# A change to a kernel

A Trainium2 kernel in Tile. Each change is traced through the code before it is run; then its result is given, and at the end why.

## The inputs

From the reference program:

~~~python
D_MODEL = 1024
BATCH = 1
SEQ = 1024
DEPTH = 1
D_MIX = D_MODEL
D_POOL = D_MIX // 2
POOL_WINDOWS = (2, 4, 8, 16)
N_POOL_GROUPS = len(POOL_WINDOWS)
POOL_GROUP = D_POOL // N_POOL_GROUPS
HEAD_DIM = 64
D_ATTN = D_MIX - D_POOL
N_HEADS = D_ATTN // HEAD_DIM
N_KV_HEADS = 2
GQA_GROUP = N_HEADS // N_KV_HEADS
D_KV = N_KV_HEADS * HEAD_DIM
WINDOW = 128
BLOCK = 128
IN_WIDTHS = (D_POOL, D_POOL, D_ATTN, D_KV, D_KV, D_ATTN)
D_IN = sum(IN_WIDTHS)
EPS = 1e-6
NEG_INF = -1e30
kernel_name = "hybrid_pool_swa_sink_parallel_heads"
_drawn_inputs = setup_inputs
def setup_inputs(seed: int = 0) -> dict:
    key = jax.random.key(seed)
    ks = jax.random.split(key, 9)
    x = jax.random.normal(ks[0], (BATCH, SEQ, D_MODEL), jnp.float32)
    w_in = jax.random.normal(ks[1], (DEPTH, D_MODEL, D_IN), jnp.float32) * D_MODEL ** -0.5
    pool_w = jax.random.normal(ks[2], (DEPTH, N_POOL_GROUPS, POOL_GROUP, POOL_GROUP), jnp.float32) * POOL_GROUP ** -0.5
    pool_scale = 1.0 + 0.1 * jax.random.normal(ks[3], (DEPTH, D_POOL), jnp.float32)
    attn_sinks = 0.5 * jax.random.normal(ks[4], (DEPTH, N_HEADS), jnp.float32)
    w_out = jax.random.normal(ks[5], (DEPTH, D_MIX, D_MODEL), jnp.float32) * D_MIX ** -0.5
    norm_pre = 1.0 + 0.1 * jax.random.normal(ks[6], (DEPTH, D_MODEL), jnp.float32)
    norm_post = 1.0 + 0.1 * jax.random.normal(ks[7], (DEPTH, D_MODEL), jnp.float32)
    return {"x": x, "w_in": w_in, "pool_w": pool_w, "pool_scale": pool_scale,
            "attn_sinks": attn_sinks, "w_out": w_out, "norm_pre": norm_pre, "norm_post": norm_post}
def setup_inputs(seed=0):
    import zlib
    import numpy as np
    out = dict(_drawn_inputs(seed))
    spreads = {}
    factors = {'attn_sinks': 5.971}
    for name, (base, spread) in spreads.items():
        noise = np.random.default_rng([zlib.crc32(name.encode()), seed]).standard_normal(out[name].shape)
        drawn = base * np.exp(spread * noise) if base else spread * noise
        out[name] = __import__('jax').numpy.asarray(drawn.astype(out[name].dtype))
    for name, factor in factors.items():
        out[name] = (out[name] * factor).astype(out[name].dtype)
    return out
~~~

## The kernel

This version passes the check below.

~~~python
from contextlib import ExitStack
from itertools import chain
import concourse.bass as bass
import concourse.tile as tile
from concourse import mybir
from concourse._compat import with_exitstack
from concourse.masks import make_identity
F16 = mybir.dt.float16
F32 = mybir.dt.float32
BF16 = mybir.dt.bfloat16
I32 = mybir.dt.int32
U16 = mybir.dt.uint16
AF = mybir.ActivationFunctionType
ALU = mybir.AluOpType
ENG = mybir.EngineType
AX = mybir.AxisListType
PSUM = bass.MemoryType.PSUM
P = 128
S = 1024
D = 1024
KT = D // P
NB = S // P
HD = 64
EPS = 1e-6
NEG = -1e30
WINDOWS = (2, 4, 8, 16)
PAD = 8
EXP_MASK = 0x7F800000
@with_exitstack
def trunk(ctx: ExitStack, tc, x, w_in, pool_w, pool_scale, attn_sinks, w_out, norm_pre, norm_post, out):
    nc = tc.nc
    x = x[0]
    out = out[0]
    w_in = w_in[0].rearrange("(kt p) n -> p kt n", p=P)
    w_out = w_out[0]
    const = ctx.enter_context(tc.tile_pool(name="const", bufs=1))
    big = ctx.enter_context(tc.tile_pool(name="big", bufs=1))
    wst = ctx.enter_context(tc.tile_pool(name="wst", bufs=3))
    t4 = ctx.enter_context(tc.tile_pool(name="t4", bufs=6))
    small = ctx.enter_context(tc.tile_pool(name="small", bufs=4))
    att = tc.alloc_tile_pool(name="att", bufs=1)
    ps_acc = ctx.enter_context(tc.tile_pool(name="ps_acc", bufs=3, space=PSUM))
    ps_sc = ctx.enter_context(tc.tile_pool(name="ps_sc", bufs=2, space=PSUM))
    ps_tr = ctx.enter_context(tc.tile_pool(name="ps_tr", bufs=2, space=PSUM))
    ps_pv = ctx.enter_context(tc.tile_pool(name="ps_pv", bufs=1, space=PSUM))
    def col(name, bufs=None):
        return small.tile([P, 1], F32, tag=name, name=name, bufs=bufs)
    def work(name, n=S):
        t = t4.tile([P, PAD + S], F32, tag="t4", name=name)
        return t[:, :n]
    def half_of(half):
        return slice(half * 512, (half + 1) * 512)
    def block_of(n):
        return slice(n * P, (n + 1) * P)
    def pow2_of(absmax, p, s, e=14):
        nc.vector.tensor_scalar(
            p.bitcast(I32), absmax.bitcast(I32), EXP_MASK, None, op0=ALU.bitwise_and
        )
        nc.vector.tensor_scalar(p, p, 2.0**-40, 2.0**-e, op0=ALU.max, op1=ALU.mult)
        nc.vector.reciprocal(s, p)
    def all_max(m):
        a = col("amall")
        nc.gpsimd.partition_all_reduce(a, m, P, bass.bass_isa.ReduceOp.max)
        return a
    def absmax(src, m=None):
        axis = AX.X if len(src.shape) == 2 else AX.XY
        m = col("am") if m is None else m
        nc.vector.tensor_reduce(m, src, axis=axis, op=ALU.max, apply_absolute_value=True)
        return m
    def abssum(src, junk):
        m = col("as")
        nc.scalar.activation(junk.bitcast(BF16), src, AF.Abs, accum_out=m)
        return m
    def split(src, s, hi, lo):
        nc.scalar.activation(hi, src, AF.Copy, scale=s)
        nc.vector.scalar_tensor_tensor(lo, src, s, hi, op0=ALU.mult, op1=ALU.subtract)
    x_tiles = {}
    def load_x(tt):
        t = work(f"x{tt}")
        nc.sync.dma_start(t, x[block_of(tt), :])
        x_tiles[tt] = t
    def cols_of(kind, c):
        if kind == "u":
            return [(c * P, P)]
        if kind == "pg":
            return [(512 + c * P, P)]
        if kind == "q":
            return [(1024 + c * HD, HD), (1024 + 256 + c * HD, HD)]
        if kind == "k":
            return [(1536, P)]
        if kind == "v":
            return [(1664, P)]
        return [(1792 + c * HD, HD), (1792 + 256 + c * HD, HD)]
    raws = {}
    def load_w(ch, t=None):
        if t is None:
            t = wst.tile([P, KT, P], F32, tag="wraw", name="wraw", bufs=2)
        else:
            t = t.rearrange("p (kt n) -> p kt n", n=P)
        o = 0
        for c0, n in cols_of(*ch):
            nc.sync.dma_start(t[:, :, o : o + n], w_in[:, :, c0 : c0 + n])
            o += n
        raws[ch] = t
    order = (
        [("v", 0), ("k", 0)]
        + [("q", c) for c in range(4)]
        + [("u", c) for c in range(4)]
        + [("pg", c) for c in range(4)]
        + [("ag", c) for c in range(4)]
    )
    load_x(0)
    load_w(order[0])
    gk = const.tile([P, KT], F32, name="gk")
    nc.scalar.dma_start(gk, norm_pre[0].rearrange("(kt p) -> p kt", p=P))
    load_x(1)
    load_x(2)
    load_w(order[1])
    load_x(3)
    gkmax = const.tile([P, 1], F32, name="gkmax")
    nc.vector.tensor_reduce(gkmax, gk, axis=AX.X, op=ALU.max, apply_absolute_value=True)
    ident = const.tile([P, P], F32, name="ident")
    make_identity(nc, ident)
    warm = const.tile([P, 512], F16, name="warm")
    nc.vector.memset(warm, 0.0)
    def warm_up(n):
        t = ps_pv.tile([P, 512], F32, tag="pv", name="warmed")
        for _ in range(n):
            nc.tensor.matmul(t, warm[:, :P], warm, start=True, stop=True)
    mhalf = const.tile([P, 1], F32, name="mhalf")
    nc.gpsimd.memset(mhalf, -0.5)
    hT = big.tile([P, 2, KT, S], F16, tag="hT", name="hT")
    cat = big.tile([P, KT, S], F32, name="cat")
    kst = att.tile([P, 2, 2, S], F16, name="kst")
    qst = att.tile([P, 8, S], F16, name="qst")
    wo = big.tile([P, 2, KT, D], F16, name="wo")
    vst = att.tile([P, 2, NB, P], F16, name="vst")
    whl = {}
    wp = {}
    def bound_w(ch, w=None):
        raw = raws[ch]
        if w is None:
            w = wst.tile([P, 2, KT, P], F16, tag="whl", name="whl")
        whl[ch] = w
        m = absmax(raw) if ch[0] in ('k',) else abssum(raw, w[:, 0])
        b = col("wb")
        nc.vector.tensor_tensor(b, m, gkmax, op=ALU.mult)
        return b
    def gain_w(ch, dst, eng, k0, k1):
        r = raws[ch][:, k0:k1, :]
        g = gk[:, k0:k1].unsqueeze(2).broadcast_to(list(r.shape))
        eng.tensor_tensor(dst[:, k0:k1, :], r, g, op=ALU.mult)
    def scale_w(ch, a, e=14):
        p = col("wp", bufs=8)
        s = col("ws")
        pow2_of(a, p, s, e)
        wp[ch] = p
        return s
    def split_w(ch, s):
        split(raws.pop(ch), s, whl[ch][:, 0], whl[ch][:, 1])
    def prep_w(ch):
        b = bound_w(ch)
        gain_w(ch, raws[ch], nc.gpsimd, 0, KT)
        split_w(ch, scale_w(ch, all_max(b)))
    def unscale(ch):
        u = col("wu", bufs=4)
        nc.vector.tensor_scalar(u, wp[ch], 2.0**-9, None, op0=ALU.mult)
        return u
    rstds = {}
    h_tiles = {}
    def norm_scan(tt):
        junk = t4.tile([P, 1024], BF16, tag="gt", name="junk", bufs=2)
        ss = col("ss")
        nc.scalar.activation(junk, x_tiles[tt], AF.Square, accum_out=ss)
        ms = col("ms")
        nc.vector.tensor_scalar(
            ms, ss, 2.0**-18 / D, 2.0**-18 * EPS, op0=ALU.mult, op1=ALU.add
        )
        rstd = col("rstd")
        nc.gpsimd.tensor_tensor(rstd, ms, mhalf, op=ALU.pow)
        rstds[tt] = rstd
    def norm_scale(tt):
        h = work(f"h{tt}")
        xt, rstd = x_tiles.pop(tt), rstds.pop(tt)
        a, b = half_of(0), half_of(1)
        nc.vector.tensor_scalar(h[:, a], xt[:, a], rstd, None, op0=ALU.mult)
        nc.gpsimd.tensor_tensor(h[:, b], xt[:, b], rstd.broadcast_to([P, 512]), op=ALU.mult)
        h_tiles[tt] = h
    def norm_dma(tt):
        xt, rstd = x_tiles.pop(tt), rstds.pop(tt)
        t = t4.tile([P, 2 * (PAD + S)], F16, tag="t4", name=f"hl{tt}")
        hl = t[:, : 2 * S].rearrange("p (a d) -> p a d", a=2)
        split(xt, rstd, hl[:, 0], hl[:, 1])
        nc.sync.dma_start_transpose(
            hT[:, :, :, block_of(tt)].rearrange("p a k t -> p (a k) t"), t[:, : 2 * S]
        )
    def norm_flip(tt, b):
        pool, tag = ((ps_tr, "tr"), (ps_sc, "sc"))[b]
        tp = pool.tile([P, 512], F32, tag=tag, name="tp")
        for i in range(4):
            nc.tensor.transpose(tp[:, block_of(i)], h_tiles[tt][:, block_of(4 * b + i)], ident)
        tv = tp.rearrange("p (i t) -> p i t", t=P)
        ks = slice(4 * b, 4 * b + 4)
        hi = hT[:, 0, ks, block_of(tt)]
        nc.scalar.copy(hi, tv)
        nc.vector.tensor_tensor(hT[:, 1, ks, block_of(tt)], tv, hi, op=ALU.subtract)
    PASSES = ((0, 0), (0, 1), (1, 0))
    DOWN = 2.0**-19
    def v_tile(tt):
        w = whl[("v", 0)]
        pv = ps_acc.tile([P, 512], F32, tag="acc", name="pv")
        n = 0
        for a, b in PASSES:
            for k in range(KT):
                nc.tensor.matmul(
                    pv[:, :P], hT[:, b, k, block_of(tt)], w[:, a, k, :],
                    start=n == 0, stop=n == 3 * KT - 1,
                )
                n += 1
        split(pv[:, :P], DOWN, vst[:, 0, tt, :], vst[:, 1, tt, :])
    def proj(ch, half):
        w = whl[ch]
        acc = ps_acc.tile([P, 512], F32, tag="acc", name="acc")
        n = 0
        for k in range(KT):
            for a, b in PASSES:
                nc.tensor.matmul(
                    acc, w[:, a, k, :], hT[:, b, k, half_of(half)],
                    start=n == 0, stop=n == 3 * KT - 1,
                )
                n += 1
        return acc
    halves = (slice(0, HD), slice(HD, P))
    def finish_k(acc, half):
        hs = half_of(half)
        for kv in range(2):
            own, other = halves[kv], halves[1 - kv]
            split(acc[own], DOWN, kst[own, 0, kv, hs], kst[own, 1, kv, hs])
            for part in range(2):
                nc.vector.tensor_copy(kst[other, part, kv, hs], kst[own, part, kv, hs])
    def finish_q(c, acc, half):
        hs = half_of(half)
        for kv in range(2):
            own, other = halves[kv], halves[1 - kv]
            split(acc[own], DOWN, qst[own, 2 * c + kv, hs], qst[other, 2 * c + kv, hs])
    vo = const.tile([P, 1], F32, name="vo")
    ku = const.tile([P, 1], F32, name="ku")
    qu = const.tile([P, 4], F32, name="qu")
    def scale_v():
        nc.vector.tensor_scalar(vo, wp[("v", 0)], 2.0**-2, None, op0=ALU.mult)
    def scale_k():
        nc.vector.tensor_scalar(ku, wp[("k", 0)], 2.0**20 * HD**-0.5, None, op0=ALU.mult)
    def scale_q(c):
        nc.vector.tensor_scalar(qu[:, c : c + 1], wp[("q", c)], ku, None, op0=ALU.mult)
    KH = KT // 2
    tsum = wo.rearrange("p a k d -> p (a k d)").rearrange(
        "p (i a k t) -> p i a k t", i=4, a=2, k=KH
    )
    def part_of_cat(r0, i=2):
        t = cat[:, r0 : r0 + 2, :].rearrange("p r t -> p (r t)").bitcast(F16)
        return t.rearrange("p (i a k t) -> p i a k t", i=i, a=2, t=P)
    def right_sums(t, ha1, ha2, hb1, hb2, engines=(nc.vector,) * 4):
        t1, t2, t3, t4_ = t
        e1, e2, e3, e4 = engines
        e1.tensor_tensor(t1, ha2, ha1, op=ALU.subtract)
        e3.tensor_tensor(t3, hb2, ha2, op=ALU.subtract)
        e2.tensor_tensor(t2, hb2, t1, op=ALU.subtract)
        e4.tensor_tensor(t4_, hb1, t2, op=ALU.subtract)
    def token_sums(n):
        right_sums(
            [tsum[:, i, :, :, block_of(n)] for i in range(4)],
            *(
                hT[:, :, kh * KH : (kh + 1) * KH, th * 512 + n * P : th * 512 + (n + 1) * P]
                for kh in range(2) for th in range(2)
            ),
        )
    def left_sums(w, s):
        s1, s2, s3, s4 = (s[:, i] for i in range(4))
        w1a, w1b, w2a, w2b = (c[:, :, kh * KH : (kh + 1) * KH] for c in w for kh in range(2))
        nc.vector.tensor_tensor(s1, w2a, w2b, op=ALU.add)
        nc.vector.tensor_tensor(s2, s1, w1a, op=ALU.subtract)
        nc.vector.tensor_tensor(s3, w1a, w2a, op=ALU.subtract)
        nc.vector.tensor_tensor(s4, w1b, s2, op=ALU.subtract)
    def operands(w, s, right, t):
        def wk(c, kh):
            return lambda a, k: w[c][:, a, kh * KH + k, :]
        def sk(i):
            return lambda a, k: s[:, i, a, k, :]
        def hk(kh, th):
            return lambda a, k: right[:, a, kh * KH + k, half_of(th)]
        def tk(i):
            return lambda a, k: t[:, i, a, k, :]
        def high(c, th):
            return [(w[c][:, 0, k, :], right[:, 0, k, half_of(th)]) for k in range(KT)]
        def cross(left, right):
            return [(left(a, k), right(1 - a, k)) for a in range(2) for k in range(KH)]
        return wk, sk, hk, tk, high, cross
    def products(acc, pairs):
        for i, (a, b) in enumerate(pairs):
            nc.tensor.matmul(acc, a, b, start=i == 0, stop=i == len(pairs) - 1)
    def scale_pair(chs, bounds):
        b = col("wb")
        nc.vector.tensor_tensor(b, *bounds, op=ALU.max)
        s = scale_w(chs[0], all_max(b), 12)
        wp[chs[1]] = wp[chs[0]]
        return s
    def prep_pair(chs, w):
        bounds = [bound_w(ch, t) for ch, t in zip(chs, w)]
        for ch in chs:
            gain_w(ch, raws[ch], nc.gpsimd, 0, KT)
        s = scale_pair(chs, bounds)
        for ch in chs:
            split_w(ch, s)
    def pair(w, s, y, scale, pushes=()):
        wk, sk, hk, tk, high, cross = operands(w, s, hT, tsum)
        n = [0]
        def mm(pairs):
            if n[0] in pushes:
                push_attention()
            pool, tag = ((ps_acc, "acc"), (ps_tr, "tr"))[n[0] % 2]
            n[0] += 1
            acc = pool.tile([P, 512], F32, tag=tag, name="pacc")
            products(acc, pairs)
            return acc
        def copy(dst, acc):
            nc.scalar.activation(dst, acc, AF.Copy, scale=scale)
        def add(dst, acc, src):
            nc.vector.scalar_tensor_tensor(dst, acc, scale, src, op0=ALU.mult, op1=ALU.add)
        y11, y12, y21, y22 = (c[:, half_of(th)] for c in y for th in range(2))
        copy(y12, mm(cross(wk(0, 0), hk(0, 0))))
        add(y11, mm(high(0, 0) + cross(wk(0, 1), hk(1, 0))), y12)
        copy(y22, mm(high(1, 1)))
        copy(y21, mm(high(1, 0) + cross(wk(1, 1), tk(3))))
        add(y12, mm(cross(sk(1), tk(1))), y12)
        v_ = t4.tile([P, 512], F32, tag="gt", name="v", bufs=2)
        add(v_, mm(cross(sk(2), tk(2))), y12)
        nc.gpsimd.tensor_tensor(y21, y21, v_, op=ALU.add)
        nc.gpsimd.tensor_tensor(y22, y22, v_, op=ALU.add)
        p5 = t4.tile([P, 512], F32, tag="gt", name="p5", bufs=2)
        copy(p5, mm(cross(sk(0), tk(0))))
        nc.gpsimd.tensor_tensor(y12, y12, p5, op=ALU.add)
        nc.gpsimd.tensor_tensor(y22, y22, p5, op=ALU.add)
        add(y12, mm(high(0, 1) + cross(sk(3), hk(1, 1))), y12)
    sinks = const.tile([P, 8], F32, name="sinks")
    nsinks = const.tile([P, 8], F32, name="nsinks")
    pscale = const.tile([P, 4], F32, name="pscale")
    pw = const.tile([P, 4, P], F32, name="pw")
    post = const.tile([P, D], F32, name="post")
    early = const.tile([P, 1], F32, name="early")
    scales = const.tile([P, NB // 2], F32, name="scales")
    eps_of = const.tile([P, NB // 2, 2], F32, name="eps_of")
    bias = const.tile([P, 8, P], BF16, name="bias")
    bias0 = const.tile([P, 8, P], BF16, name="bias0")
    own_key = const.tile([P, 2, P], BF16, name="own_key")
    invc = const.tile([P, 16], F32, name="invc")
    sinks_r = const.tile([P, 8], F32, name="sinks_r")
    def load_constants():
        nc.sync.dma_start(sinks_r, attn_sinks[0:1, :].partition_broadcast(P))
        nc.sync.dma_start(pscale, pool_scale[0].rearrange("(g p) -> p g", p=P))
        nc.sync.dma_start(pw, pool_w[0].rearrange("g c d -> c g d"))
        nc.sync.dma_start(post, norm_post[0:1, :].partition_broadcast(P))
    def constants():
        nc.gpsimd.tensor_copy(
            sinks.rearrange("p (c kv) -> p c kv", kv=2),
            sinks_r.rearrange("p (kv c) -> p c kv", kv=2),
        )
        nc.gpsimd.tensor_scalar(nsinks, sinks, -1.0, 0.0, op0=ALU.mult, op1=ALU.add)
        cnt = const.tile([P, 16], F32, name="cnt")
        nc.gpsimd.iota(
            cnt, [[1, 16]], base=1, channel_multiplier=0, allow_small_or_imprecise_dtypes=True
        )
        nc.vector.reciprocal(invc, cnt)
        nc.gpsimd.memset(own_key, 1.0)
        nc.gpsimd.affine_select(
            own_key, own_key, pattern=[[0, 2], [-1, P]], compare_op=ALU.is_ge, fill=0.0,
            base=0, channel_multiplier=1,
        )
        near = work("near", P)
        far = work("far", P)
        for t, base in ((near, 0), (far, P)):
            nc.gpsimd.iota(
                t, [[-1, P]], base=base, channel_multiplier=1,
                allow_small_or_imprecise_dtypes=True,
            )
        nc.vector.copy_predicated(far, own_key[:, 0, :].bitcast(U16), near)
        for j in range(8):
            h = j // 2 + 4 * (j % 2)
            nc.gpsimd.tensor_scalar(
                bias[:, j, :], far, -(2.0 ** -(h + 1)), 0.0, op0=ALU.mult, op1=ALU.add
            )
        nc.gpsimd.affine_select(
            bias0, bias, pattern=[[0, 8], [-1, P]], compare_op=ALU.is_ge, fill=NEG,
            base=0, channel_multiplier=1,
        )
    att_s = {}
    def scores(n):
        st = att.tile([P, 8, P], F32, tag="st", name="st", bufs=2)
        for c in range(4):
            sc = ps_sc.tile([P, 2, 2, P], F32, tag="sc", name="sc")
            k0 = 0 if n else 1
            for kv in range(2):
                for part in range(2):
                    nc.tensor.matmul(
                        sc[:, kv, k0:, :], qst[:, 2 * c + kv, block_of(n)],
                        kst[:, part, kv, (n - 1 + k0) * P : (n + 1) * P],
                        start=part == 0, stop=part == 1,
                    )
            if n:
                nc.vector.copy_predicated(
                    sc[:, :, 0, :], own_key.bitcast(U16), sc[:, :, 1, :]
                )
            nc.vector.scalar_tensor_tensor(
                st[:, 2 * c : 2 * c + 2, :], sc[:, :, k0, :], qu[:, c : c + 1],
                (bias if n else bias0)[:, 2 * c : 2 * c + 2, :], op0=ALU.mult, op1=ALU.add,
            )
        negm = small.tile([P, 8], F32, tag="negm", name="negm")
        nc.vector.tensor_reduce(negm, st, axis=AX.X, op=ALU.max, negate=True)
        nc.vector.tensor_tensor(negm, negm, nsinks, op=ALU.min)
        sums = small.tile([P, 8], F32, tag="sums", name="sums")
        for j in range(8):
            nc.scalar.activation(
                st[:, j, :], st[:, j, :], AF.Exp, bias=negm[:, j : j + 1],
                accum_out=sums[:, j : j + 1],
            )
        es = small.tile([P, 8], F32, tag="es", name="es")
        nc.vector.tensor_tensor(es, sinks, negm, op=ALU.add)
        nc.scalar.activation(es, es, AF.Exp)
        nc.vector.tensor_tensor(sums, sums, es, op=ALU.add)
        r = small.tile([P, 8], F32, tag="r", name="r")
        nc.vector.reciprocal(r, sums)
        nc.gpsimd.tensor_tensor(st, st, r.unsqueeze(2).broadcast_to([P, 8, P]), op=ALU.mult)
        att_s[n] = st
    att_p = {}
    def transposes(n):
        st = att_s.pop(n)
        ph = att.tile([P, 2, 8, P], F16, tag="ph", name="ph")
        split(st, 4096.0, ph[:, 0], ph[:, 1])
        full = att.tile([P, 2, 8, P], F16, tag="full", name="full")
        nc.sync.dma_start_transpose(
            full.rearrange("p a j t -> p (a j) t"), ph.rearrange("p a j s -> p (a j s)")
        )
        if n == 0:
            att_p[n] = [(0, full)]
            return
        own = att.tile([P, 2, 8, P], F16, tag="own", name="own")
        f, o = (t.rearrange("p a j t -> p (a j) t") for t in (full, own))
        nc.gpsimd.affine_select(
            o, f, pattern=[[0, 16], [1, P]], compare_op=ALU.is_ge, fill=0.0,
            base=0, channel_multiplier=-1,
        )
        nc.gpsimd.affine_select(
            f, f, pattern=[[0, 16], [-1, P]], compare_op=ALU.is_ge, fill=0.0,
            base=-1, channel_multiplier=1,
        )
        att_p[n] = [(n, own), (n - 1, full)]
    def pv_mm(n):
        parts = att_p.pop(n)
        pv = ps_pv.tile([P, 512], F32, tag="pv", name="pvo")
        total = 3 * len(parts)
        i = 0
        for tt, t in parts:
            for a, b in PASSES:
                for kv in range(2):
                    nc.tensor.matmul(
                        pv[kv * HD : (kv + 1) * HD, :],
                        vst[:, a, tt, kv * HD : (kv + 1) * HD], t[:, b, kv::2, :],
                        start=i == 0, stop=i == total - 1,
                    )
                i += 1
        nc.scalar.activation(
            cat[:, 4:8, block_of(n)], pv.rearrange("p (c t) -> p c t", t=P), AF.Copy, scale=vo
        )
    def pool_windows(g, ug):
        w = WINDOWS[g]
        cur = ug
        d = 1
        while d < w:
            nxt = work("win", PAD + S)
            if 2 * d < w:
                nc.gpsimd.memset(nxt[:, :PAD], 0.0)
            eng = nc.vector if g >= 2 else nc.gpsimd
            eng.tensor_tensor(
                nxt[:, PAD:], cur[:, PAD:], cur[:, PAD - d : PAD - d + S], op=ALU.add
            )
            cur = nxt
            d *= 2
        res = work("pooled")
        nc.vector.scalar_tensor_tensor(
            res, cur[:, PAD:], 1.0 / w, ug[:, PAD:], op0=ALU.mult, op1=ALU.subtract
        )
        first = slice(PAD, PAD + w - 1)
        nc.gpsimd.tensor_tensor(cur[:, first], cur[:, first], invc[:, : w - 1], op=ALU.mult)
        nc.gpsimd.tensor_tensor(res[:, : w - 1], cur[:, first], ug[:, first], op=ALU.subtract)
        return res
    def pool_mm(g, res):
        for half in range(2):
            acc = ps_acc.tile([P, 512], F32, tag="acc", name="pacc")
            nc.tensor.matmul(acc, pw[:, g, :], res[:, half_of(half)], start=True, stop=True)
            nc.scalar.activation(
                cat[:, g, half_of(half)], acc, AF.Copy, scale=pscale[:, g : g + 1]
            )
    krow = const.tile([P, KT], F32, name="krow")
    def prep_wo(k):
        raw = work(f"wo{k}")
        if k < 4:
            nc.sync.dma_start(raw, w_out[block_of(k), :])
        else:
            for kv in range(2):
                r0 = 512 + (k - 4 + 4 * kv) * HD
                nc.sync.dma_start(raw[kv * HD : (kv + 1) * HD, :], w_out[r0 : r0 + HD, :])
        s = col("wos")
        m = absmax(raw) if k < 4 else abssum(raw, wo[:, 0, k, :])
        pow2_of(m, krow[:, k : k + 1], s, 12)
        split(raw, s, wo[:, 0, k, :], wo[:, 1, k, :])
    late = {}
    def close_attention():
        att.release()
        lp = ctx.enter_context(tc.tile_pool(name="late", bufs=1, reuse_waits="tile"))
        late["t"] = lp.tile([P, 4, 2, KH, 512], F16, name="wt")
        late["pool"] = lp
    def wo_sums(k):
        right_sums(
            [late["t"][:, i, :, k, :] for i in range(4)],
            *(wo[:, :, kh * KH + k, half_of(th)] for kh in range(2) for th in range(2)),
            engines=(nc.vector, nc.vector, nc.vector, nc.gpsimd),
        )
    out_in = {}
    def pair_of(j):
        return cat[:, :, 2 * j * P : 2 * (j + 1) * P]
    def early_max():
        absmax(pair_of(0)[:, : KT - 1], early)
    def scale_out(j):
        cs = pair_of(j)
        if j == 0:
            m = absmax(cs[:, KT - 1, :])
            nc.vector.tensor_tensor(m, m, early, op=ALU.max)
        else:
            m = absmax(cs)
        s, eps = scales[:, j : j + 1], eps_of[:, j, :]
        pow2_of(all_max(m), col("cp"), s, 12)
        for b in range(2):
            nc.vector.tensor_scalar(eps[:, b : b + 1], s, s, EPS, op0=ALU.mult, op1=ALU.mult)
    def two_prep(j):
        xr = [work(f"xr{2 * j + b}") for b in range(2)]
        for b in range(2):
            nc.sync.dma_start(xr[b], x[block_of(2 * j + b), :])
        cs = pair_of(j)
        if j % 2 == 0:
            c = late["pool"].tile([P, 2, KT, 2 * P], F16, tag="c", name="c")
            sm = late["pool"].tile([P, 4, 2, KH, P], F16, tag="s", name="sm")
        else:
            both = big.tile([P, 2, 2 * KT * P * 2], F16, tag="hT", name="both")
            c = both[:, 0].rearrange("p (a k t) -> p a k t", a=2, k=KT)
            sm = both[:, 1].rearrange("p (i a k t) -> p i a k t", i=4, a=2, k=KH)
        w = [c[:, :, :, block_of(b)] for b in range(2)]
        s, eps = scales[:, j : j + 1], [eps_of[:, j, b : b + 1] for b in range(2)]
        for b in range(2):
            nc.scalar.activation(w[b][:, 0], cs[:, :, block_of(b)], AF.Copy, scale=s)
        out_in[j] = (xr, eps, w, sm)
        yield
        if 2 <= j + 1 < NB // 2:
            scale_out(j + 1)
            yield
        nc.vector.scalar_tensor_tensor(
            c[:, 1], cs, s, c[:, 0], op0=ALU.mult, op1=ALU.subtract
        )
        yield
        left_sums(w, sm)
        yield
    def two_mm(j, nxt):
        xr, eps, w, sm = out_in.pop(j)
        wk, sk, hk, tk, high, cross = operands(w, sm, wo, late["t"])
        def step():
            next(nxt, None)
        def mm(pool, tag, pairs):
            acc = pool.tile([P, 512], F32, tag=tag, name="y")
            products(acc, pairs)
            return acc
        last = j == NB // 2 - 1
        o = [work(f"o{2 * j + b}") for b in range(2)]
        if last:
            yp = late["pool"].tile([P, 2, D], F32, tag="c", name="yp")
        halves_of = [[o[blk][:, half_of(nh)] for nh in range(2)] for blk in range(2)]
        (y11, y12), (y21, y22) = halves_of
        squares, factors = ([], []), {}
        def square(src, blk):
            junk = wst.tile([P, 512], BF16, tag="whl", name="junk")
            q = col("yss")
            nc.scalar.activation(junk, src, AF.Square, accum_out=q)
            squares[blk].append(q)
        def factor(blk):
            for q in squares[blk]:
                nc.vector.scalar_tensor_tensor(
                    eps[blk], q, 1.0 / D, eps[blk], op0=ALU.mult, op1=ALU.add
                )
            factors[blk] = col("yf")
            nc.gpsimd.tensor_tensor(factors[blk], eps[blk], mhalf, op=ALU.pow)
        def finish(blk):
            f = factors[blk]
            for nh in range(2):
                hs = half_of(nh)
                y = halves_of[blk][nh]
                rows = xr[blk][:, hs]
                if last:
                    nc.vector.scalar_tensor_tensor(
                        y, yp[:, blk, hs], f, rows, op0=ALU.mult, op1=ALU.add
                    )
                else:
                    nc.vector.scalar_tensor_tensor(
                        y, y, f, post[:, hs], op0=ALU.mult, op1=ALU.mult
                    )
                    nc.gpsimd.tensor_tensor(y, y, rows, op=ALU.add)
                q = nc.scalar if last and nh == 1 else nc.sync
                q.dma_start(out[block_of(2 * j + blk), hs], y)
        def close(blk, nh, acc):
            y = halves_of[blk][nh]
            add(y, acc, y)
            square(y, blk)
            if last:
                hs = half_of(nh)
                nc.vector.tensor_tensor(yp[:, blk, hs], y, post[:, hs], op=ALU.mult)
        def add(dst, acc, src):
            nc.vector.tensor_tensor(dst, acc, src, op=ALU.add)
        def make_y11():
            return mm(ps_acc, "acc", high(0, 0) + cross(wk(0, 1), hk(1, 0)))
        step()
        a22 = mm(ps_pv, "pv", high(1, 1))
        a11 = None if last else make_y11()
        nc.scalar.copy(y11, mm(ps_acc, "acc", cross(wk(0, 0), hk(0, 0))))
        a6 = mm(ps_acc, "acc", cross(sk(1), tk(1)))
        add(y12, a6, y11)
        step()
        if not last:
            close(0, 0, a11)
        add(y21, mm(ps_tr, "tr", cross(sk(2), tk(2))), y12)
        step()
        nc.scalar.copy(y22, mm(ps_sc, "sc", cross(sk(0), tk(0))))
        eng = nc.vector if last else nc.gpsimd
        eng.tensor_tensor(y12, y12, y22, op=ALU.add)
        eng.tensor_tensor(y22, y22, y21, op=ALU.add)
        step()
        a12 = mm(ps_sc, "sc", high(0, 1) + cross(sk(3), hk(1, 1)))
        close(1, 1, a22)
        close(0, 1, a12)
        if not last:
            factor(0)
            finish(0)
        step()
        a21 = mm(ps_tr, "tr", high(1, 0) + cross(wk(1, 1), tk(3)))
        close(1, 0, a21)
        if last:
            a11 = make_y11()
        factor(1)
        finish(1)
        if last:
            close(0, 0, a11)
            factor(0)
            finish(0)
    v, k = order[:2]
    parts = [part_of_cat(r) for r in (0, 4, 0)]
    sums = [part_of_cat(r, 4) for r in (2, 6, 2, 2)]
    with tc.manual_schedule(engines={ENG.PE, ENG.Activation, ENG.DVE, ENG.Pool, ENG.SP}):
        norm_scan(0)
        norm_scale(0)
        bv = bound_w(v)
        gained = work("gained").rearrange("p (kt n) -> p kt n", n=P)
        gain_w(v, gained, nc.vector, 0, 4)
        av = all_max(bv)
        gain_w(v, gained, nc.gpsimd, 4, KT)
        raws[v] = gained
        sv = scale_w(v, av)
        norm_flip(0, 0)
        norm_flip(0, 1)
        warm_up(10)
        split_w(v, sv)
        norm_scan(1)
        norm_scale(1)
        norm_scan(2)
        flips, ahead = 6, 5
        for tt in range(1, NB):
            if tt + 3 < NB:
                load_x(tt + 3)
            if tt + 2 < NB:
                norm_scan(tt + 2)
            if tt + 1 < NB:
                (norm_scale if tt + 1 < flips else norm_dma)(tt + 1)
            if tt < flips:
                norm_flip(tt, 0)
                norm_flip(tt, 1)
            if tt == 1:
                bk = bound_w(k)
                gain_w(k, raws[k], nc.gpsimd, 0, 4)
            if tt == 2:
                gain_w(k, raws[k], nc.gpsimd, 4, KT)
                ak = all_max(bk)
            if tt == 3:
                sk = scale_w(k, ak)
            if tt == 4:
                split_w(k, sk)
                for j, ch in enumerate(order[2:4]):
                    load_w(ch, cat[:, 4 + j, :])
            if tt == 6:
                bq = [bound_w(ch, parts[0][:, j]) for j, ch in enumerate(order[2:4])]
                for ch in order[2:4]:
                    gain_w(ch, raws[ch], nc.gpsimd, 0, KT)
            if tt <= ahead:
                v_tile(tt - 1)
            if tt == 7:
                ka = proj(k, 0)
                for t in range(ahead, NB):
                    v_tile(t)
                sq = scale_pair(order[2:4], bq)
                for ch in order[2:4]:
                    split_w(ch, sq)
                load_constants()
                scale_k()
                finish_k(ka, 0)
    constants()
    scale_v()
    ATT = [0, 1, 3, 4, 6, 7, 9, 10, 12, 13]
    nblk = [0]
    def push_attention():
        n = nblk[0]
        if n < NB:
            scores(n)
        if 1 <= n <= NB:
            transposes(n - 1)
        if 2 <= n <= NB + 1:
            pv_mm(n - 2)
        nblk[0] += 1
    for n in range(4):
        token_sums(n)
    finish_k(proj(k, 1), 1)
    pooled = []
    for p in range(4):
        chs = order[2 + 2 * p : 4 + 2 * p]
        nxt = order[4 + 2 * p : 6 + 2 * p]
        if p < 3:
            w = parts[p]
            w = [w[:, 0], w[:, 1]]
        else:
            w = [whl[ch] for ch in chs]
        left_sums(w, sums[p])
        for ch in nxt:
            load_w(ch)
        if p < 2:
            prep_pair(nxt, [parts[p + 1][:, j] for j in range(2)])
        elif p == 2:
            prep_pair(nxt, [None, None])
        else:
            prep_w(nxt[0])
        if p < 2:
            for _, c in chs:
                scale_q(c)
            y = [work("yq") for _ in chs]
            pair(w, sums[p], y, 1.0)
            for (_, c), t in zip(chs, y):
                for half in range(2):
                    finish_q(c, t[:, half_of(half)], half)
        else:
            wu = unscale(chs[0])
            ug = [work("ug", PAD + S) for _ in chs]
            for t in ug:
                nc.gpsimd.memset(t[:, :PAD], 0.0)
            pair(w, sums[p], [t[:, PAD:] for t in ug], wu, ((), (), (0, 2, 7), (0, 4, 7))[p])
            for (_, c), t in zip(chs, ug):
                pooled.append((c, pool_windows(c, t)))
            if p == 3:
                for _ in range(2):
                    pool_mm(*pooled.pop(0))
    first = 10
    for i, ch in enumerate(order[first:], start=first):
        kind, c = ch
        if i + 2 < len(order):
            load_w(order[i + 2])
        if i + 1 < len(order):
            prep_w(order[i + 1])
        wu = unscale(ch)
        k = c + (4 if kind == "ag" else 0)
        prep_wo(k)
        if k == 5:
            close_attention()
        for i_k in {5: (0, 1), 6: (2,), 7: (3,)}.get(k, ()):
            wo_sums(i_k)
        for half in range(2):
            if i == len(order) - 1 and half == 1:
                break
            if 2 * i + half - 12 in ATT:
                push_attention()
            acc = proj(ch, half)
            hs = half_of(half)
            if half == 1 and pooled:
                pool_mm(*pooled.pop(0))
            gt = t4.tile([P, 512], F32, tag="gt", name="gt", bufs=2)
            nc.scalar.activation(gt, acc, AF.Silu, scale=wu)
            nc.vector.scalar_tensor_tensor(
                cat[:, k, hs], gt, krow[:, k : k + 1], cat[:, k, hs],
                op0=ALU.mult, op1=ALU.mult,
            )
    early_max()
    with tc.manual_schedule(engines={ENG.DVE}):
        def run(g, n=9):
            for _ in range(n):
                next(g, None)
        scale_out(0)
        run(two_prep(0))
        acc = proj(ch, 1)
        gt = t4.tile([P, 512], F32, tag="gt", name="gt", bufs=2)
        nc.scalar.activation(gt, acc, AF.Silu, scale=wu)
        hs = half_of(1)
        nc.vector.scalar_tensor_tensor(
            cat[:, k, hs], gt, krow[:, k : k + 1], cat[:, k, hs], op0=ALU.mult, op1=ALU.mult
        )
        scale_out(1)
        for j in range(4):
            two = two_prep(j + 1) if j < 3 else iter(())
            two_mm(j, two)
            run(two)
_INS = ["x", "w_in", "pool_w", "pool_scale", "attn_sinks", "w_out", "norm_pre", "norm_post"]
_OUTS = [((1, 1024, 1024), "float32")]
def kernel(**inputs):
    import numpy as _np
    import concourse.bacc as _bacc
    import concourse.tile as _tile
    from concourse import mybir as _mybir
    from concourse.bass_utils import run_bass_kernel_spmd as _run
    nc = _bacc.Bacc("TRN2", target_bir_lowering=False, num_devices=1)
    arrays, args = {}, []
    for name in _INS:
        a = _np.ascontiguousarray(inputs[name])
        arrays[f"in_{name}_dram"] = a
        args.append(
            nc.dram_tensor(
                f"in_{name}_dram", a.shape, _mybir.dt.from_np(a.dtype), kind="ExternalInput"
            ).ap()
        )
    for i, (shape, dtype) in enumerate(_OUTS):
        dt = _mybir.dt.from_np(_np.dtype(dtype))
        args.append(nc.dram_tensor(f"out_{i}_dram", shape, dt, kind="ExternalOutput").ap())
    with _tile.TileContext(nc, schedule_with_timeline_sim=True) as tc:
        trunk(tc, *args)
    r = _run(nc, [arrays], core_ids=[0])
    got = tuple(r.results[0][f"out_{i}_dram"] for i in range(len(_OUTS)))
    return got[0]
~~~

## The check

Each version is built for the chip and then run in the instruction-level simulator with its race detector on. The run must end, and the outputs must be finite and agree with the reference within bounds. A version can fail by a data race, a semaphore race, a deadlock, NaN or inf, wrong values, a read of memory that it has not written, or a refusal by the build. The simulator fills memory that was never written with NaN and refuses most reads of bytes that still belong to an earlier tile. Tile gives a tile its slot at its first write; tiles of one tag take their slots in the order in which the code first writes them, while other ready work may be reordered; a deadlock over slots is found when the kernel is built.

## Change 1, to the kernel above

~~~diff
--- before.py
+++ after.py
@@ -516,14 +516,18 @@
     def close_attention():
         att.release()
         lp = ctx.enter_context(tc.tile_pool(name="late", bufs=1, reuse_waits="tile"))
-        late["t"] = lp.tile([P, 4, 2, KH, 512], F16, name="wt")
+        late["t"] = lp.tile([P, 4, KT, 512], F16, name="wt")
         late["pool"] = lp
     def wo_sums(k):
-        right_sums(
-            [late["t"][:, i, :, k, :] for i in range(4)],
-            *(wo[:, :, kh * KH + k, half_of(th)] for kh in range(2) for th in range(2)),
-            engines=(nc.vector, nc.vector, nc.vector, nc.gpsimd),
-        )
+        t1, t2, t3, t4 = (late["t"][:, i, k, :] for i in range(4))
+        h1, h2 = (wo[:, 0, k, half_of(i)] for i in range(2))
+        l1, l2 = (wo[:, 1, k, half_of(i)] for i in range(2))
+        (nc.gpsimd if k < 8 else nc.vector).tensor_tensor(t1, l2, l1, op=ALU.subtract)
+        nc.vector.tensor_scalar(t2, h2, 2.0**-11, None, op0=ALU.mult)
+        nc.vector.tensor_tensor(t3, t2, l2, op=ALU.subtract)
+        nc.vector.tensor_tensor(t2, t2, t1, op=ALU.subtract)
+        nc.vector.tensor_scalar(t4, t2, 2.0**11, None, op0=ALU.mult)
+        (nc.gpsimd if k < 4 else nc.vector).tensor_tensor(t4, h1, t4, op=ALU.subtract)
     out_in = {}
     def pair_of(j):
         return cat[:, :, 2 * j * P : 2 * (j + 1) * P]
@@ -547,11 +551,11 @@
         cs = pair_of(j)
         if j % 2 == 0:
             c = late["pool"].tile([P, 2, KT, 2 * P], F16, tag="c", name="c")
-            sm = late["pool"].tile([P, 4, 2, KH, P], F16, tag="s", name="sm")
+            sm = late["pool"].tile([P, 4, KT, P], F16, tag="s", name="sm")
         else:
             both = big.tile([P, 2, 2 * KT * P * 2], F16, tag="hT", name="both")
             c = both[:, 0].rearrange("p (a k t) -> p a k t", a=2, k=KT)
-            sm = both[:, 1].rearrange("p (i a k t) -> p i a k t", i=4, a=2, k=KH)
+            sm = both[:, 1].rearrange("p (a k t) -> p a k t", a=4, k=KT)
         w = [c[:, :, :, block_of(b)] for b in range(2)]
         s, eps = scales[:, j : j + 1], [eps_of[:, j, b : b + 1] for b in range(2)]
         for b in range(2):
@@ -565,11 +569,24 @@
             c[:, 1], cs, s, c[:, 0], op0=ALU.mult, op1=ALU.subtract
         )
         yield
-        left_sums(w, sm)
+        (h1, l1), (h2, l2) = ((c[:, 0], c[:, 1]) for c in w)
+        s1, s2, s3, s4 = (sm[:, i] for i in range(4))
+        nc.vector.tensor_scalar(s1, l2, 2.0**11, None, op0=ALU.mult)
+        nc.vector.tensor_tensor(s1, s1, h2, op=ALU.add)
+        nc.vector.tensor_tensor(s2, s1, h1, op=ALU.subtract)
+        nc.vector.tensor_tensor(s3, h1, h2, op=ALU.subtract)
+        nc.vector.tensor_scalar(s4, s2, 2.0**-11, None, op0=ALU.mult)
+        nc.vector.tensor_tensor(s4, l1, s4, op=ALU.subtract)
         yield
     def two_mm(j, nxt):
         xr, eps, w, sm = out_in.pop(j)
-        wk, sk, hk, tk, high, cross = operands(w, sm, wo, late["t"])
+        (h1, l1), (h2, l2) = ((c[:, 0], c[:, 1]) for c in w)
+        s1, s2, s3, s4 = (sm[:, i] for i in range(4))
+        t1, t2, t3, t4_ = (late["t"][:, i] for i in range(4))
+        w1, w2 = (wo[:, 0, :, half_of(i)] for i in range(2))
+        l_w1 = wo[:, 1, :, half_of(0)]
+        def over(*pairs):
+            return [(a[:, k, :], b[:, k, :]) for a, b in pairs for k in range(KT)]
         def step():
             next(nxt, None)
         def mm(pool, tag, pairs):
@@ -622,31 +639,31 @@
         def add(dst, acc, src):
             nc.vector.tensor_tensor(dst, acc, src, op=ALU.add)
         def make_y11():
-            return mm(ps_acc, "acc", high(0, 0) + cross(wk(0, 1), hk(1, 0)))
+            return mm(ps_acc, "acc", over((h1, w1), (l1, w1)))
         step()
-        a22 = mm(ps_pv, "pv", high(1, 1))
+        a22 = mm(ps_pv, "pv", over((h2, w2)))
         a11 = None if last else make_y11()
-        nc.scalar.copy(y11, mm(ps_acc, "acc", cross(wk(0, 0), hk(0, 0))))
-        a6 = mm(ps_acc, "acc", cross(sk(1), tk(1)))
+        nc.scalar.copy(y11, mm(ps_acc, "acc", over((h1, l_w1))))
+        a6 = mm(ps_acc, "acc", over((s2, t2)))
         add(y12, a6, y11)
         step()
         if not last:
             close(0, 0, a11)
-        add(y21, mm(ps_tr, "tr", cross(sk(2), tk(2))), y12)
+        add(y21, mm(ps_tr, "tr", over((s3, t3))), y12)
         step()
-        nc.scalar.copy(y22, mm(ps_sc, "sc", cross(sk(0), tk(0))))
+        nc.scalar.copy(y22, mm(ps_sc, "sc", over((s1, t1))))
         eng = nc.vector if last else nc.gpsimd
         eng.tensor_tensor(y12, y12, y22, op=ALU.add)
         eng.tensor_tensor(y22, y22, y21, op=ALU.add)
         step()
-        a12 = mm(ps_sc, "sc", high(0, 1) + cross(sk(3), hk(1, 1)))
+        a12 = mm(ps_sc, "sc", over((h1, w2), (s4, w2)))
         close(1, 1, a22)
         close(0, 1, a12)
         if not last:
             factor(0)
             finish(0)
         step()
-        a21 = mm(ps_tr, "tr", high(1, 0) + cross(wk(1, 1), tk(3)))
+        a21 = mm(ps_tr, "tr", over((h2, w1), (l2, t4_)))
         close(1, 0, a21)
         if last:
             a11 = make_y11()
~~~

### Trace

1. The hunks in order.
 - `close_attention`: `wt` goes from `[P, 4, 2, KH, 512]` to `[P, 4, KT, 512]`.
 - `wo_sums(k)`: new body, six instructions on DVE and Pool. It reads `wo` row `k` and writes `late["t"][:, i, k, :]`.
 - `two_prep`: `sm` becomes `[P, 4, KT, P]` in both branches, and `left_sums` is replaced by six DVE instructions.
 - `two_mm`: new views and an `over` helper replace `operands`.
 - The seven products take new operand lists. Their pools and tags (`acc`, `pv`, `tr`, `sc`) stay.
 - No hunk touches the final loop over `order[first:]`, where `wo_sums` is called.

2. Sizes. `wt` was 4·2·4·512·2 = 32768 bytes per partition and is now 4·8·512·2 = 32768. `sm` was 4·2·4·128·2 = 8192 and is now 4·8·128·2 = 8192. In the odd branch `both[:, 1]` holds 2·8·128·2 = 4096 fp16 elements, and `"p (a k t)"` with a=4, k=8 gives t=128. Space is unchanged and the rearrange divides evenly.

3. Is the algebra right? Take A = [[h1, 2^11·l1], [h2, 2^11·l2]] and B = [[lw1, lw2], [2^-11·w1, 2^-11·w2]], where AB is the cross term.
 - Left: s1 = h2 + 2^11·l2, s2 = s1 − h1, s3 = h1 − h2, s4 = l1 − 2^-11·s2.
 - Right: t1 = lw2 − lw1, t2 = 2^-11·w2 − t1, t3 = 2^-11·w2 − lw2, t4 = w1 − 2^11·t2.
 - `t3` is written from `t2` before `t2` takes off `t1`, as needed.
 - y11 = h1·w1 + l1·w1 + h1·lw1.
 - y12 starts as h1·lw1 + s2·t2, then gains s1·t1 and h1·w2 + s4·w2.
 - y21 is the early y12 plus s3·t3, plus h2·w1 + l2·t4.
 - y22 = s1·t1 + early y21 + h2·w2.
 These are Winograd's seven products with the high terms added, so the identity holds over all eight k.

4. Range and rounding. `pow2_of(..., 12)` scales values below 2^13, so the low part is at most about 2. Then |s1| ≤ 2^13 + 2^12 and |s2| is below 2^15. |t2| ≤ about 8, 2^11·t2 ≤ 2^14, and |t4| ≤ 2^13 + 2^14. All lie under fp16's maximum. Rounding of sums is about 2^-11 of terms that are themselves about 2^-11 of the result, the order of the split's own error. No overflow appears.

5. Name shadowing. `t4` inside `wo_sums` is a local there, and no `t4.tile` call occurs in that function. `two_mm` uses `t4_`, and `work` keeps the outer pool. In `two_prep` the `c` in the generator expression is scoped to it, so the outer `c` survives. Names resolve.

6. Engine legality. Every new elementwise operand is fp16 in SBUF, and Pool is given `t1` and `t4` only from SBUF. The Trainium skill's PSUM page bars GpSimd from PSUM, and none is touched. All operands start at partition 0. Each `tensor_scalar` has an immediate and one input. Cross-engine order between `t1` (Pool) and `t2` (DVE) is a tracked tile dependency.

7. PSUM groups. `over((h1, w1), (l1, w1))` has 16 pairs and `over((s2, t2))` has 8. `products` sets `start` at i == 0 and `stop` at the last, one group per bank. Outputs are `[P, 512]` F32, 2048 bytes, one bank. A left operand `a[:, k, :]` is `[128, 128]` and a right one is `[128, 512]`. Shapes agree.

8. Who writes each row of `late["t"]` before `two_mm` reads it? The reader is `for k in range(KT)`, k = 0..7, over `t1`, `t2`, `t3` and `t4_`. The writer is `wo_sums(k)`, which now fills exactly one index k of the eight: `late["t"][:, i, k, :]`. Its callers are one line:
`for i_k in {5: (0, 1), 6: (2,), 7: (3,)}.get(k, ()): wo_sums(i_k)`.
 - At k = 5: rows 0 and 1.
 - At k = 6: row 2.
 - At k = 7: row 3.
 - At every other k the tuple is empty.
 Before the change one call covered both `a` parts of one of KH = 4 rows, so four calls filled 4·2·4 slices. Now four calls fill 4·4 of 4·8 slices. Rows 4 to 7 of each `i`, bytes 4096 to 8191 of each 8192-byte block, have no writer. A search for another write to `late["t"]` finds only the tile creation.

9. What lies in those bytes? `att.release()` gives back `kst` 8192, `qst` 16384, `vst` 4096, `st` 2·4096, and `ph`, `full`, `own` at 4096 each: 49152 bytes in all. The `late` pool needs 32768 + 8192 + 8192 = 49152 and is opened right after the release. The unwritten rows therefore most plausibly lie over released attention tiles, whose bytes still belong to them as the check counts it. If any lay on virgin memory they would be NaN fill. Either way the read is of bytes that the tile never wrote.

10. When is it met? In `two_mm(0, ...)`, `a22`, `a11` and `over((h1, l_w1))` use only `wo` and `c`. `wo` is filled by `prep_wo(0..7)` for all eight rows, and `w` by `two_prep`. The fourth product, `over((s2, t2))`, reaches k = 4 at its fifth matmul and takes `t2[:, 4, :]` as moving operand. Nothing conditional stands before it, so every schedule meets it.

11. The remaining place, `sm`: the six new DVE lines write `sm[:, 0..3]` over all eight k, since `h1` and the rest are `[P, KT, P]`. It is fully written before `two_mm` pops it, so only `late["t"]` is short.

12. Weighing. Algebra, range, space and engines close. The one fault is certain: the row index widened to eight while the calls still stop at 3, so half of `wt` is read unwritten. The forecast is a refused read of bytes that `wt` never wrote, ahead of any NaN or wrong value in an output.

Verdict before the run: it reads memory that it has not written, or goes out of bounds (chance of passing: 2 in 100).

### Result

The version read memory that it had not written, or went out of bounds.

~~~text
RuntimeError: Attempt to read data for sbuf tensor wt_2397 (id: 319) accessed memory that's potentially conflicting with
  - qst_113 (line 135, id: 20)
~~~

## Trying a fix

Step 8 found it: `wo_sums` is called only for rows 0 to 3 of eight. The message's read of `wt_2397` (id 319) meets the bytes of `qst_113` (line 135, id 20), which step 9 expected under unwritten rows. The repair must call rows 4 to 7 after `prep_wo` fills them.

~~~diff
--- before.py
+++ after.py
@@ -798,5 +798,5 @@
         if k == 5:
             close_attention()
-        for i_k in {5: (0, 1), 6: (2,), 7: (3,)}.get(k, ()):
+        for i_k in {5: (0, 1, 2, 3), 6: (4, 5, 6), 7: (7,)}.get(k, ()):
             wo_sums(i_k)
         for half in range(2):
~~~

The eight calls fill all 4·8 slices of `wt`, and each row is used only after its own `prep_wo`: rows 0 to 3 at k = 5, rows 4 to 6 at k = 6, row 7 at k = 7. No tile grows. The added DVE and Pool work comes after `att.release()` and has tracked dependencies. What remains is numerical: fp16 rounding in the scaled sums, which step 4 bounds near the split's own error. A pass is likely. Chance of passing: 90 in 100.

The patched version passed the check.

The run confirms that the missing rows of `wt` were the fault and that the outputs stay within bounds; the patched version was not run on a chip. The patch cures the fault: all eight rows now have a writer, each placed after its `prep_wo(k)`. It gives up no part of the change and adds no order beyond the tracked dependencies of the added calls. The printed code shows no other place to mend.

## Why change 1 failed

The rule is the check's: most reads of bytes that still belong to an earlier tile are refused, and the read of `wt` here was. A tile's shape and byte size do not make its rows written; a write to them through that tile does.

Before the change the same four calls were enough, because each covered both parts of one `KH` row, and `operands` read only `KH` rows per part.

A chip would be harmed too, though this was not run. By the code, matmuls would take leftover bytes, likely old `qst` data, as factors of `y12`, `y21` and `y22`.

The trace in hindsight. Step 8 decided it, by setting the four `wo_sums` calls against `range(KT)`; its counts hold, and so do step 9's sums. Step 9's "most plausibly" over released tiles is borne out by the first run, and its alternative of NaN fill was not what that run reported.

One step has false words. Step 1 says "The seven products take new operand lists"; the diff changes eight `mm` calls: `make_y11`, `a22`, `over((h1, l_w1))`, `a6`, `over((s3, t3))`, `over((s1, t1))`, `a12` and `a21`. Seven is the count of Winograd's cross products, as step 3 uses it.

Step 10's claim that the read is unconditional fits the result. The passing run of the patched version agrees with steps 3 and 4 on the algebra and the range.

To carry over. When a change widens the range of an index inside a helper, as `wo_sums` went from `KH` rows to `KT`, recount the caller's list of indices against the reader's loop, even where the caller is not in the diff and the tile's byte size is unchanged.
